# A change to a kernel

A Trainium2 kernel in raw Bass. Each change is traced through the code before it is run; then its result is given, and at the end why.

## The inputs

From the reference program:

~~~python
D_MODEL = 1024
BATCH = 1
SEQ = 256
DEPTH = 2
CHUNK = 64
PLE_DIM = 256
EPS = 1e-6
N_EVEN = (DEPTH + 1) // 2
N_ODD = DEPTH // 2
MIX_WIDTH = D_MODEL
A_HEADS = 8
A_HEAD_DIM = MIX_WIDTH // 2 // A_HEADS
A_WIDTH = A_HEADS * A_HEAD_DIM
GMLP_BLOCK = 128
B_WIDTH = MIX_WIDTH - A_WIDTH
CONV_W = 3
AB_IN = 2 * A_WIDTH + 3 * B_WIDTH
C_HEAD_DIM = 128
C_HEADS = D_MODEL // C_HEAD_DIM
C_WIDTH = C_HEADS * C_HEAD_DIM
D_FF = ((8 * D_MODEL // 3 + 127) // 128) * 128
N_EXPERTS = 8
TOP_K = 2
E_FF = 7 * D_MODEL // 2
kernel_name = "hybrid_gmlp_shortconv_hgrn2_moe_trunk"
_drawn_inputs = setup_inputs
def setup_inputs(seed: int = 0) -> dict:
    key = jax.random.key(seed)
    ks = iter(jax.random.split(key, 32))
    f32 = jnp.float32
    def nrm(shape, scale):
        return jax.random.normal(next(ks), shape, f32) * scale
    return {
        "x": nrm((BATCH, SEQ, D_MODEL), 1.0),
        "p": nrm((DEPTH, BATCH, SEQ, PLE_DIM), 1.0),
        "norm_g": 1.0 + nrm((DEPTH, 4, D_MODEL), 0.1),
        "w_in_ab": nrm((N_EVEN, D_MODEL, AB_IN), D_MODEL ** -0.5),
        "a_ln_g": 1.0 + nrm((N_EVEN, A_WIDTH), 0.1),
        "a_ln_b": nrm((N_EVEN, A_WIDTH), 0.1),
        "a_ws": nrm((N_EVEN, A_HEADS, GMLP_BLOCK, GMLP_BLOCK), GMLP_BLOCK ** -0.5),
        "a_bs": 1.0 + nrm((N_EVEN, A_HEADS, GMLP_BLOCK), 0.1),
        "b_conv": nrm((N_EVEN, CONV_W, B_WIDTH), CONV_W ** -0.5),
        "w_out_ab": nrm((N_EVEN, MIX_WIDTH, D_MODEL), MIX_WIDTH ** -0.5),
        "ffn_w_gu": nrm((N_EVEN, D_MODEL, 2 * D_FF), D_MODEL ** -0.5),
        "ffn_w_down": nrm((N_EVEN, D_FF, D_MODEL), D_FF ** -0.5),
        "w_in_c": nrm((N_ODD, D_MODEL, 4 * C_WIDTH), D_MODEL ** -0.5),
        "lb_param": nrm((DEPTH, C_WIDTH), 0.5),
        "c_onorm_g": 1.0 + nrm((N_ODD, C_WIDTH), 0.1),
        "w_out_c": nrm((N_ODD, C_WIDTH, D_MODEL), C_WIDTH ** -0.5),
        "w_router": nrm((N_ODD, D_MODEL, N_EXPERTS), D_MODEL ** -0.5),
        "b_router": nrm((N_ODD, N_EXPERTS), 0.01),
        "e_w_gu": nrm((N_ODD, N_EXPERTS, D_MODEL, 2 * E_FF), D_MODEL ** -0.5),
        "e_w_down": nrm((N_ODD, N_EXPERTS, E_FF, D_MODEL), E_FF ** -0.5),
        "ple_w_proj": nrm((DEPTH, PLE_DIM, D_MODEL), PLE_DIM ** -0.5),
        "ple_w_gate": nrm((DEPTH, D_MODEL, D_MODEL), D_MODEL ** -0.5),
    }
def setup_inputs(seed=0):
    import zlib
    import numpy as np
    out = dict(_drawn_inputs(seed))
    spreads = {}
    factors = {}
    for name, (base, spread) in spreads.items():
        noise = np.random.default_rng([zlib.crc32(name.encode()), seed]).standard_normal(out[name].shape)
        drawn = base * np.exp(spread * noise) if base else spread * noise
        out[name] = __import__('jax').numpy.asarray(drawn.astype(out[name].dtype))
    for name, factor in factors.items():
        out[name] = (out[name] * factor).astype(out[name].dtype)
    return out
~~~

## The kernel

This version passes the check below. Parts that the changes do not touch are left out, as marked.

~~~python
from contextlib import ExitStack
import concourse.bass as bass
from concourse import mybir
ALU = mybir.AluOpType
ACT = mybir.ActivationFunctionType
AXX = mybir.AxisListType.X
F32 = mybir.dt.float32
F32R = mybir.dt.float32r
BF16 = mybir.dt.bfloat16
I32 = mybir.dt.int32
U8 = mybir.dt.uint8
P = 128
RING = 6
RAW = 3
GW = 2048
HW = GW // 2
N = 512
EPS = 1e-6
V_N00, V_N02, V_N10, V_N12, V_LB0, V_LB1, V_ABS, V_CONV, V_COLS = 0, 8, 16, 24, 32, 40, 48, 56, 68
def trunk(nc, x_d, pT_d, columns_d, norm_g, w_in_ab, a_ln_g, a_ln_b, wsT_d, w_out_ab, ffn_w_gu,
          ffn_w_down, w_in_c, c_onorm_g, w_out_c, w_router, b_router, e_w_gu, e_w_down,
          ple_w_proj, ple_w_gate, out_d):
    _, SEQ, D = x_d.shape
    T = SEQ // P
    KT = D // P
    HK = KT // 2
    FF = ffn_w_down.shape[1]
    FB = FF // 256
    E = e_w_down.shape[1]
    EF = e_w_down.shape[2]
    EU = EF // N
    ITEM = 6 * EU
    XTRA = T * P * 2 // (P + 1)
    ITEMS = E + XTRA
# ... lines 35 to 43 left out
    G_MOE = G_OUTC + 4
    assert G_MOE % RING == 0 and ITEM % RING == 0 and G_MOE % RAW == 0
    with ExitStack() as ctx:
        def sb(name, shape, dt=F32):
            return ctx.enter_context(nc.sbuf_tensor(name, shape, dt))
# ... lines 49 to 51 left out
        w_hi = sb("w_hi", [P, RING, GW], F32R)
        w_lo = sb("w_lo", [P, RING, GW], F32R)
        x = sb("x", [P, T, D])
        xn = sb("xn", [P, T, D])
        xT_hi = sb("xT_hi", [P, KT, SEQ], F32R)
        xT_lo = sb("xT_lo", [P, KT, SEQ], F32R)
        gain = sb("gain", [P, D])
        hT_hi = sb("hT_hi", [P, N], F32R)
        hT_lo = sb("hT_lo", [P, N], F32R)
        SC = sb("SC", [P, 9 * 1024 + 8])
        ident = sb("ident", [P, P])
        ones = sb("ones", [P, P])
        before = sb("before", [P, P])
        iota_c = sb("iota_c", [P, P])
        seg = sb("seg", [P, 7, P], U8)
# ... lines 67 to 74 stand in the diff
        lbc = sb("lbc", [P, 4, HEADS])
        rt = sb("rt", [P, 384])
        tab = sb("tab", [P, 2, T, ITEMS + 2])
        selT = sb("selT", [P, T, P], F32R)
        cur = sb("cur", [P, 2, T])
        itab = sb("itab", [1, 8], I32)
        PS = ctx.enter_context(nc.psum_tensor("PS", [P, 8, N], F32))
        def area(k, n=1):
            return SC[:, 1024 * k:1024 * (k + n)]
        wr = SC[:, 1024:1024 + KT * E].rearrange("p (k e) -> p k e", k=KT)
# ... lines 85 to 94 left out
        ybT = area(7).rearrange("p (k s) -> p k s", k=HK)
        uu = xn[:, 0, :].rearrange("p (t n) -> p t n", t=T)
# ... lines 97 to 103 stand in the diff
        pgate = area(6, 2).rearrange("p (t c n) -> p t c n", t=T, c=2)
        qT = area(0, 2).rearrange("p (h s) -> p h s", h=HEADS)
        kT = area(2, 2).rearrange("p (h s) -> p h s", h=HEADS)
        attn = area(4, 2).rearrange("p (h t n) -> p h t n", h=HEADS, t=T)
        attx = area(6).rearrange("p (h n) -> p h n", h=HEADS)
        iv = area(7, 2).rearrange("p (t n) -> p t n", t=T)
# ... lines 110 to 116 left out
        acc = area(0, 2).rearrange("p (t n) -> p t n", t=T)
        ye_hi, ye_lo = xT_hi[:, :, P:2 * P], xT_lo[:, :, P:2 * P]
        sel = SC[:, 4 * 1024:4 * 1024 + T * P].rearrange("p (t c) -> p t c", t=T)
        x_full = [sem(f"x_full{t}") for t in range(T)]
        raw_full = [(sem(f"raw_full{i}a"), sem(f"raw_full{i}b")) for i in range(RING)]
        hi_done, lo_done, used = sem("hi_done"), sem("lo_done"), sem("used")
        gain_full, gain_free = sem("gain_full"), sem("gain_free")
# ... lines 124 to 126 left out
        s_wsE, s_wr = sem("wsT_ready"), sem("wr_split")
        xT_psum, xT_act, xT_ready = sem("xT_psum"), sem("xT_act"), sem("xT_ready")
# ... lines 129 to 131 left out
        x_ready, y_half = sem("x_ready"), sem("y_half")
# ... lines 133 to 137 left out
        silu_done, h_ready, cur_step = sem("silu_done"), sem("h_ready"), sem("cur_step")
        hT_psum, hT_act, hT_ready = sem("hT_psum"), sem("hT_act"), sem("hT_ready")
        pT_act, pT_ready = sem("pT_act"), sem("pT_ready")
        gate_act = sem("gate_act")
# ... lines 142 to 148 left out
        lg_done, lg_max, lg_exp, sel_cnt, cnt_done, table_ready = (
            sem("lg_done"), sem("lg_max"), sem("lg_exp"), sem("sel_cnt"), sem("cnt_done"), sem("table_ready"))
        sel_ready, tsel_psum, selT_ready = sem("sel_ready"), sem("tsel_psum"), sem("selT_ready")
        gat_done, xg_act, xg_ready = sem("gathered"), sem("xg_act"), sem("xg_ready")
        ye_act, ye_ready, sc_done, acc_done = sem("ye_act"), sem("ye_ready"), sem("scattered"), sem("acc_done")
        dve_step, pool_step = sem("dve_step"), sem("pool_step")
        stored = sem("stored")
# ... lines 156 to 161 left out
        def raw_count(g, turns):
            if g < G_MOE:
                return turns * (16 * RING // RAW) + 16 * (g // RAW + 1)
            return turns * 16 + 16 * ((g - G_MOE) // RING + 1 + (G_MOE // RAW if g % RING < RAW else 0))
# ... lines 166 to 172 stand in the diff
            return 2 * (stage * T + t) + c + 1
        def rstd(n, t):
            return ss[:, 6 + t:7 + t] if n == 0 else lbc[:, 2, 2 * (n - 1) + t:2 * (n - 1) + t + 1]
        def y_rstd(t):
            return lbc[:, 2, 6 + t:7 + t]
        block = ctx.enter_context(nc.Block())
        @block.sync
        def _(sp):
            def load(g, src, turns=0, first=False):
                back = RAW if g < G_MOE or first else RING
                for s in range(2):
                    part = slice(s * HW, (s + 1) * HW)
                    if g >= RAW:
                        sp.wait_ge(lo_done, turns * 2 * RING + (2 * (g - back) + s + 1))
                    sp.dma_start(raw_part(g, s), src[:, part]).then_inc(raw_full[raw_slot(g)][s], 16)
            sp.dma_start(x[:, 0, :], x_d[0, 0:P, :]).then_inc(x_full[0], 16)
            sp.dma_start(vcol[:, :], columns_d).then_inc(columns_full, 16)
# ... lines 190 to 211 left out
            def load_proj(layer, g, turns=0):
                load(g, ple_w_proj[layer].rearrange("(p r) n -> p (r n)", p=P), turns)
# ... lines 214 to 228 left out
            def unit_gu(g, e, u, turns, first=False):
                for q in range(4):
                    if first and q == RAW:
                        sp.wait_ge(o_ready, T)
                    src = e_w_gu[bass.ds(e, 1), bass.ds(u * 4 + q, 1), :, :]
                    load(g + q, src.rearrange("e g p n -> p (e g n)"), turns, first and q < RAW)
            def unit_down(g, e, u, turns):
                for j in range(2):
                    src = dn[bass.ds(e, 1), bass.ds(u * (N * D) + j * 256 * D, 256 * D)]
                    load(g + j, src.rearrange("e (p m) -> p (e m)", p=P), turns)
            def load_item(i, e, following):
                with sp.Fori(0, EU - 1) as u:
                    unit_gu(G_MOE + 4, e, u + 1, i * EU + u)
                    unit_down(G_MOE + 8, e, u, i * EU + u)
                if following is not None:
# ... lines 244 to 251 stand in the diff
                load_item(i, i, i + 1)
            sp.wait_ge(table_ready, 1)
            last_item = sp.value_load(itab[0:1, 0:1], min_val=E - 1, max_val=ITEMS - 1)
# ... lines 255 to 258 left out
                    load_item(i, e, following)
            e = sp.value_load(itab[0:1, bass.ds(last_item - (E - 2), 1)], min_val=0, max_val=E - 1)
# ... lines 261 to 269 stand in the diff
            def step(ins):
                count[0] += 1
                ins.then_inc(pool_step, 1)
                pool.wait_ge(pool_step, count[0])
# ... lines 274 to 280 left out
            pool.iota(iota_c[:, :].bitcast(I32), pattern=[[1, P]], base=0, channel_multiplier=0).then_inc(seg_in, 1)
            pool.iota(rt[:, 0:P].bitcast(I32), pattern=[[0, P]], base=0, channel_multiplier=1).then_inc(seg_in, 1)
            pool.wait_ge(lo_done, 2)
            pool.dma_start(wr[:, :, :], w_router).then_inc(router_full, 16)
# ... lines 285 to 302 left out
        def _(pe):
            def split_matmul(out, a_hi, a_lo, b_hi, b_lo, start, stop):
                pe.matmul(out, a_hi, b_hi, start=start, stop=False, skip_group_check=True)
                pe.matmul(out, a_lo, b_hi, start=False, stop=False, skip_group_check=True)
                return pe.matmul(out, a_hi, b_lo, start=False, stop=stop, skip_group_check=True)
            banks_of = ((0, 1), (2, 3), (4, 5), (6, 7), (4, 6), (5, 7), (4, 1), (5, 2))
            OUT, OUT_FINAL = 4, 6
# ... lines 310 to 346 left out
            def turn_x(stage, t, final=False):
                for b in range(2):
                    pe.wait_ge(x_ready, x_count(stage, t, b))
                    turn_half(x, t, b, final)
# ... lines 351 to 458 left out
            def proj_half(layer, g, kk, turns=0):
                pe.wait_ge(lo_done, turns * 2 * RING + (2 * g + kk + 1))
                for c in range(2):
                    for t in range(T):
                        a_hi, a_lo = (v[:, kk * T + t, :] for v in pT_split[layer])
                        w = slice(kk * D + c * N, kk * D + (c + 1) * N)
                        m = split_matmul(PS[:, embed_banks[layer][2 * c + t], :], a_hi, a_lo,
                                         w_hi[:, g % RING, w], w_lo[:, g % RING, w], kk == 0, kk == 1)
                m.then_inc(used, 1)
            def ple_gate(g, stage, xt, following, final, turns=0):
                pair = OUT_FINAL if final else OUT
                tile_by_tile([(g + j, pair + j // 2, j % 2, j % 2 == 0, j % 2 == 1) for j in range(4)],
                             xt, [lambda: turn_x(stage, 1, final)] + following, True, turns)
# ... lines 472 to 531 left out
            for t in range(T):
                for hd in range(HEADS):
                    o = PS[:, 2 * t + hd // 4, (hd % 4) * P:(hd % 4 + 1) * P]
                    m = pe.matmul(o, attn[:, hd, t, :], iv[:, t, hd * HD:(hd + 1) * HD], start=True, stop=(t == 0),
                                  skip_group_check=True)
                    if t == 1:
                        m = pe.matmul(o, attx[:, hd, :], iv[:, 0, hd * HD:(hd + 1) * HD], start=False, stop=True,
                                      skip_group_check=True)
# ... lines 540 to 544 left out
            turn_o(0)
            tile_by_tile([(G_OUTC + n, OUT + n // 2, n % 2, n % 2 == 0, n % 2 == 1) for n in range(4)], 4 * T,
# ... lines 547 to 559 stand in the diff
            pe.matmul(PS[:, 1, 0:E], before[:, :], chosen[:, 0, :], start=True, stop=True, skip_group_check=True)
            pe.matmul(PS[:, 1, E:2 * E], before[:, :], chosen[:, 1, :], start=True, stop=False, skip_group_check=True)
            pe.matmul(PS[:, 1, E:2 * E], ones[:, :], chosen[:, 0, :], start=False, stop=True, skip_group_check=True)
            pe.matmul(PS[:, 1, 2 * E:3 * E], ones[:, :], chosen[:, 0, :], start=True, stop=False, skip_group_check=True)
            pe.matmul(PS[:, 1, 2 * E:3 * E], ones[:, :], chosen[:, 1, :], start=False, stop=True,
                      skip_group_check=True).then_inc(cnt_done, 1)
# ... lines 566 to 575 left out
            def scatter(base=0):
                for t in range(T):
                    for c in range(2):
                        o, q = PS[:, (4, base)[t] + c, :], slice(HK * c, HK * (c + 1))
                        pe.matmul(o, selT[:, t, :], ye_hi[:, q, :], start=True, stop=False, skip_group_check=True)
                        m = pe.matmul(o, selT[:, t, :], ye_lo[:, q, :], start=False, stop=True, skip_group_check=True)
                    m.then_inc(sc_done, 1)
# ... lines 583 to 604 left out
            def unit_down(g, n, last, turns):
                pe.wait_ge(hT_ready, n)
                for j in range(2):
                    for r in range(2):
                        pe.wait_ge(lo_done, turns * 2 * RING + (2 * (g + j) + r + 1))
                        for c in range(2):
                            a = slice((j * 2 + r) * P, (j * 2 + r + 1) * P)
                            w = slice(r * D + c * N, r * D + (c + 1) * N)
                            s = (g + j) % RING
# ... lines 614 to 619 stand in the diff
                    pe.wait_ge(sel_ready, i + 2)
                    gather(0)
                pe.wait_ge(ye_ready, i + 1)
# ... lines 623 to 626 left out
                pe.wait_ge(acc_done, i * T + (T + 1))
                clear((4,))
                pe.wait_ge(acc_done, i * T + 2 * T)
                clear((5,))
                with pe.Fori(0, EU - 1) as u:
                    unit_gu(G_MOE + 4, i * EU + u)
                    unit_down(G_MOE + 8, i * EU + u + (FB + 1), False, i * EU + u)
# ... lines 634 to 643 stand in the diff
                    unit_gu(G_MOE + ITEM - 2, i * EU, i * 2 + 4)
                    unit_down(G_MOE + ITEM + 2, i * EU + (FB + EU), True, i * EU)
            pe.wait_ge(xn_ready, T)
            pe.wait_ge(sel_ready, 1)
# ... lines 648 to 663 stand in the diff
                for s in range(2):
                    part = slice(s * HW, (s + 1) * HW)
                    if g >= RING:
                        act.wait_ge(used, turns * 2 * RING + (2 * (g - RING) + s + 1))
                    act.wait_ge(raw_full[raw_slot(g)][s], raw_count(g, turns))
                    act.activation(w_hi[:, g % RING, part], raw_part(g, s), ACT.Copy).then_inc(hi_done, 1)
            def product(g, turns=0):
                act.wait_ge(used, turns * 2 * RING + 2 * g)
            def his(a, b):
                for g in range(a, b):
                    hi(g)
            def xT_half(t, n, v, b, final=False):
                act.wait_ge(xT_psum, 2 * T * n + 2 * t + b + 1)
                for j in range(HK):
                    kt, src = HK * b + j, PS[:, tile_bank(t, final) + b, j * P:(j + 1) * P]
                    m = act.activation(xT_hi[:, kt, t * P:(t + 1) * P], src, ACT.Copy,
                                       scale=1.0 if v is None else vcol[:, v + kt:v + kt + 1])
                m.then_inc(xT_act, 1)
            def xT(t, n, v, final=False):
                for b in range(2):
                    xT_half(t, n, v, b, final)
# ... lines 685 to 703 left out
            for t in range(T):
# ... lines 705 to 711 stand in the diff
            product(G_AB + 2)
# ... lines 713 to 720 left out
            act.activation(cT[:, :, 2:SEQ + 2], PS[:, 2:4, :].rearrange("p b (k s) -> p (b k) s", k=2),
                           ACT.Copy).then_inc(cT_ready, 1)
# ... lines 723 to 725 left out
            act.activation(xT_hi[:, HK:KT, :], ybT, ACT.Copy).then_inc(yb_act, 1)
# ... lines 727 to 774 left out
            def pT(n):
                act.wait_ge(p_full, 16 * n)
                act.activation(pT_split[n - 1][0], pT_in.rearrange("p (k c) -> p k c", c=P), ACT.Copy).then_inc(pT_act, 1)
            def gate(t, c, final=False):
                act.activation(pgate[:, t, c, :], PS[:, tile_bank(t, final) + c, :], ACT.Sigmoid).then_inc(gate_act, 1)
            product(G_PLE0 - 2)
            pT(1)
            for c in range(2):
                act.wait_ge(y_half, Y_FFN + c + 1)
                square_psum(0, c)
            act.wait_ge(y_half, Y_FFN + 3)
# ... lines 786 to 844 left out
            def scale_x(t):
                act.wait_ge(rstd_ready, 3 * T + t + 1)
                act.activation(xn[:, t, :], x[:, t, :], ACT.Copy, scale=rstd(3, t)).then_inc(xn_ready, 1)
            for c in range(2):
                act.wait_ge(y_half, Y_OUTC + c + 1)
# ... lines 850 to 868 stand in the diff
                    for j in range(HK):
                        k = HK * b + j
                        m = act.activation(xT_hi[:, k, 0:P], PS[:, 6 + b, j * P:(j + 1) * P], ACT.Copy,
                                           scale=vcol[:, V_N12 + k:V_N12 + k + 1])
# ... lines 873 to 881 stand in the diff
            def item(i, last):
# ... lines 883 to 890 left out
                act.wait_ge(sc_done, i * T + T)
                act.activation(selT[:, :, :], PS[:, 3, 0:T * P].rearrange("p (t c) -> p t c", t=T),
                               ACT.Copy).then_inc(selT_ready, 1)
                def unit(u, end):
# ... lines 895 to 902 left out
                    hT(i * EU + u + (FB + 2), 2)
# ... lines 904 to 931 stand in the diff
            count = [0]
            def emit(ins):
                count[0] += 1
                ins.then_inc(dve_step, 1)
            def settle():
                dve.wait_ge(dve_step, count[0])
            def step(ins):
                emit(ins)
                settle()
            def lo(g, turns=0):
                for s in range(2):
                    part = slice(s * HW, (s + 1) * HW)
                    dve.wait_ge(hi_done, turns * 2 * RING + (2 * g + s + 1))
                    dve.tensor_tensor(w_lo[:, g % RING, part], raw_part(g, s), w_hi[:, g % RING, part].bitcast(F32),
                                      ALU.subtract).then_inc(lo_done, 1)
            def los(a, b):
                for g in range(a, b):
                    lo(g)
# ... lines 950 to 965 left out
            def norm_x(n, t):
                dve.wait_ge(ss_ready, T * n + t + 1)
                step(dve.tensor_scalar(nr[:, 0, t:t + 1], ss[:, 4 + t:5 + t], EPS, None, ALU.add))
                root(t, rstd(n, t))
                dve.sem_inc(rstd_ready, 1)
            def weigh_y(t, c, gains, src):
                dve.wait_ge(gain_full, 16 * gains)
                m = dve.tensor_tensor(yg[t][:, c, :], src, gain[:, c * N:(c + 1) * N], ALU.mult)
                emit(m)
                if t == T - 1 and c == 1 and gains < 5:
                    settle()
                    dve.sem_inc(gain_free, 1)
            def weigh_psum(t, c, gains):
                dve.wait_ge(y_squared, 2 * T * {1: 0, 2: 1, 4: 2}[gains] + 2 * t + c + 1)
                weigh_y(t, c, gains, PS[:, 4 + 2 * t + c, :])
            def stats_y(k, t):
                dve.wait_ge(y_squared, 2 * T * k + 2 * t + 2)
                step(dve.tensor_scalar(nr[:, 0, t:t + 1], ss[:, t:t + 1], ss[:, T + t:T + t + 1], EPS, ALU.add, ALU.add))
                root(t, y_rstd(t))
            def add_y(stage, t):
                for c in range(2):
                    xc = x[:, t, c * N:(c + 1) * N]
                    dve.scalar_tensor_tensor(out=xc, in0=yg[t][:, c, :], scalar=y_rstd(t), in1=xc,
                                             op0=ALU.mult, op1=ALU.add).then_inc(x_ready, 1)
            def xT_half(t, n, v, b, final=False):
                dve.wait_ge(xT_act, 2 * T * n + 2 * t + b + 1)
                for j in range(HK):
                    kt, src = HK * b + j, PS[:, tile_bank(t, final) + b, j * P:(j + 1) * P]
# ... lines 994 to 999 left out
                m.then_inc(xT_ready, 1)
            def xT(t, n, v, final=False):
                for b in range(2):
                    xT_half(t, n, v, b, final)
# ... lines 1004 to 1015 left out
            step(dve.tensor_tensor(lbc[:, 2, :], l0, lbc[:, 0, :], ALU.subtract))
# ... lines 1017 to 1023 stand in the diff
            ii, ir, cmp = iota_c[:, :].bitcast(I32), rt[:, 0:P].bitcast(I32), rt[:, P:2 * P]
# ... lines 1025 to 1141 left out
            def pT(n):
                dve.wait_ge(pT_act, n)
# ... lines 1144 to 1155 stand in the diff
                weigh_psum(0, c, 2)
            stats_y(1, 0)
            add_y(1, 0)
            dve.wait_ge(y_half, Y_FFN + 3)
            weigh_psum(1, 0, 2)
            dve.wait_ge(used, 2 * G_PLE0)
# ... lines 1162 to 1239 left out
            for c in range(2):
                dve.wait_ge(y_half, Y_OUTC + c + 1)
                weigh_psum(0, c, 4)
            stats_y(2, 0)
# ... lines 1244 to 1255 stand in the diff
            mx, rank = rt[:, 64:64 + T], rt[:, 80:80 + T * E]
            later = rt[:, 256:256 + E * E].rearrange("p (a b) -> p a b", a=E)
# ... lines 1258 to 1261 left out
            def by_row(v):
                return v.unsqueeze(2).broadcast_to([P, E, E])
# ... lines 1264 to 1275 stand in the diff
                                   ALU.subtract))
            dve.sem_inc(lg_max, 1)
# ... lines 1278 to 1282 left out
            step(dve.tensor_tensor(above, above, same, ALU.add))
            step(dve.tensor_reduce(rank.rearrange(tE, t=T), above, AXX, ALU.add))
# ... lines 1285 to 1316 stand in the diff
            step(dve.tensor_scalar(head[:, 0:1], head[:, 0:1], float(E - 1), None, ALU.add))
            step(dve.memset(head[:, 1:2], float(E - 1)))
# ... lines 1319 to 1326 left out
                    step(m)
            step(dve.tensor_scalar(tab[:, 0, :, E + 1:E + 1 + XTRA], tab[:, 0, :, E + 1:E + 1 + XTRA], -float(P), None, ALU.add))
# ... lines 1329 to 1343 stand in the diff
            def output(n):
                dve.wait_ge(ye_act, n)
                dve.tensor_tensor(ye_lo, PS[:, 4:6, :].rearrange("p b (k c) -> p (b k) c", k=HK), ye_hi.bitcast(F32),
                                  ALU.subtract).then_inc(ye_ready, 1)
            def add_tile(i, t, base):
                dve.wait_ge(sc_done, i * T + (t + 1))
                b = (4, base)[t]
                dve.scalar_tensor_tensor(out=acc[:, t, :], in0=PS[:, b:b + 2, :].rearrange("p b n -> p (b n)"),
                                         scalar=cur[:, 1, t:t + 1], in1=acc[:, t, :], op0=ALU.mult,
                                         op1=ALU.add).then_inc(acc_done, 1)
            def gates_of(i, steps):
                dve.tensor_copy(cur[:, 1, :].unsqueeze(2), tab[:, 1, :, bass.ds(i, 1)]).then_inc(cur_step, 1)
                dve.wait_ge(cur_step, steps)
                dve.wait_ge(acc_done, i * T + T)
# ... lines 1358 to 1361 left out
            def item(i, last):
# ... lines 1363 to 1369 left out
                def unit(u, end):
# ... lines 1371 to 1376 left out
                    lo(G_MOE + 14, i * EU + u)
                    hT(i * EU + u + (FB + 2), 2)
# ... lines 1379 to 1390 stand in the diff
                select(i + 2)
                dve.wait_ge(cur_step, i * 2 + 2)
# ... lines 1393 to 1412 stand in the diff
_LAID_OUT = ["x", "pT", "columns", "norm_g", "w_in_ab", "a_ln_g", "a_ln_b", "a_wsT", "w_out_ab", "ffn_w_gu",
             "ffn_w_down", "w_in_c", "c_onorm_g", "w_out_c", "w_router", "b_router", "e_w_gu", "e_w_down",
# ... lines 1415 to 1450 left out
~~~

## The check

Each version is built for the chip and then run in the instruction-level simulator with its race detector on. The run must end, and the outputs must be finite and agree with the reference within bounds. A version can fail by a data race, a semaphore race, a deadlock, NaN or inf, wrong values, a read of memory that it has not written, or a refusal by the build. The simulator fills memory that was never written with NaN and refuses most reads of bytes that still belong to an earlier tile. The race detector takes semaphore waits and drains, with what follows from them, as order. Queue order serves between TensorE's matmuls and transposes, except in the row-tile case below; on another engine it does not order a compute instruction's write after an earlier compute instruction's read, whatever the distance. It also counts as data races, when nothing orders them, two engines on one PSUM bank and 32-partition quadrant, reads included; two matmuls from different row tiles of one tiling mode into one bank and quadrant; and two Pool instructions in which different Q7 cores both read or both write the same 16 partitions, the cores being counted from each operand's start partition. A wait on an engine's compute instruction covers its earlier compute instructions. Most reads of SBUF or PSUM bytes last written under another tensor's name are refused, padding included.

## Change 1, to the kernel above

~~~diff
--- before.py
+++ after.py
@@ -67,8 +67,8 @@
         zeros = sb("zeros", [P, N], BF16)
         junk = sb("junk", [P, T * D], BF16)
         vcol = sb("vcol", [P, V_COLS])
-        wr_hi = sb("wr_hi", [P, KT, E], F32R)
-        wr_lo = sb("wr_lo", [P, KT, E], F32R)
+        wr_split = sb("wr_split", [P, KT, 2 * E], F32R)
+        wr_hi, wr_lo = wr_split[:, :, 0:E], wr_split[:, :, E:2 * E]
         br = sb("br", [P, E])
         ss = sb("ss", [P, 8])
         nr = sb("nr", [P, 3, 16])
@@ -97,7 +97,7 @@
         ya = xn[:, 1, :].rearrange("p (t n) -> p t n", t=T)
         yg = (area(5).rearrange("p (c n) -> p c n", c=2), area(8).rearrange("p (c n) -> p c n", c=2))
         pT_split = ((xT_hi[:, HK:KT, P:2 * P], xT_lo[:, HK:KT, P:2 * P]),
-                    (xT_hi[:, 0:HK, P:2 * P], xT_lo[:, 0:HK, P:2 * P]))
+                    (xT_hi[:, HK:KT, 0:P], xT_lo[:, HK:KT, 0:P]))
         sg = junk[:, :].bitcast(F32)[:, 0:N]
         hh = junk[:, :].bitcast(F32)[:, N:2 * N]
         pT_in = SC[:, 4 * 1024 + 512:5 * 1024]
@@ -166,7 +166,7 @@
         def tile_bank(t, final):
             return 4 - 3 * t if final else 4 + 2 * t
         embed_banks = ((0, 1, 2, 3), (0, 3, 6, 7))
-        Y_OUT, Y_FFN, Y_PLE0, Y_OUTC, Y_PLE1 = 0, 2, 5, 7, 9
+        Y_OUT, Y_FFN, Y_PLE0, Y_OUTC, Y_MOE, Y_PLE1 = 0, 2, 5, 7, 9, 10
         ROOT = D ** -0.5
         assert ROOT == 2.0 ** -5
         def x_count(stage, t, c):
@@ -244,8 +244,8 @@
                     unit_gu(G_MOE + ITEM - 2, following, 0, i * EU)
                     unit_down(G_MOE + ITEM + 2, e, EU - 1, i * EU)
                 else:
-                    load_proj(1, G_MOE + ITEM - 2, i * EU)
-                    unit_down(G_MOE + ITEM - 1, e, EU - 1, i * EU)
+                    unit_down(G_MOE + ITEM - 2, e, EU - 1, i * EU)
+                    load_proj(1, G_MOE + ITEM, i * EU)
             unit_gu(G_MOE, 0, 0, 0, True)
             sp.wait_ge(x_ready, x_count(3, T - 1, 1))
             with sp.Fori(0, E - 1) as i:
@@ -261,9 +261,11 @@
             load_item(last_item, e, None)
             load_gate(1, G_MOE + 1, last_item * EU + EU)
             for t in range(T):
-                sp.wait_ge(x_ready, x_count(5, t, 1))
-                sp.dma_start(out_d[0, t * P:(t + 1) * P, :], x[:, t, :]).then_inc(stored, 16)
-            sp.wait_ge(stored, 16 * T)
+                for c in range(2):
+                    sp.wait_ge(x_ready, x_count(5, t, c))
+                    sp.dma_start(out_d[0, t * P:(t + 1) * P, c * N:(c + 1) * N],
+                                 x[:, t, c * N:(c + 1) * N]).then_inc(stored, 16)
+            sp.wait_ge(stored, 32 * T)
         @block.gpsimd
         def _(pool):
             count = [0]
@@ -547,13 +549,17 @@
                          [lambda: turn_o(1), lambda: turn_x(3, 0)], True)
             pe.wait_ge(s_wr, 2)
             for t in range(T):
+                tok = slice(t * P, (t + 1) * P)
                 if t:
                     turn_x(3, t)
-                pe.wait_ge(xT_ready, 2 * (5 * T + t + 1))
                 for k in range(KT):
-                    tok = slice(t * P, (t + 1) * P)
-                    m = split_matmul(PS[:, 0, t * E:(t + 1) * E], xT_hi[:, k, tok], xT_lo[:, k, tok],
-                                     wr_hi[:, k, :], wr_lo[:, k, :], k == 0, k == KT - 1)
+                    if k % HK == 0:
+                        pe.wait_ge(xT_ready, 2 * (5 * T + t) + k // HK + 1)
+                    o = 2 * E * t
+                    pe.matmul(PS[:, 0, o:o + 2 * E], xT_hi[:, k, tok], wr_split[:, k, :],
+                              start=(k == 0), stop=False, skip_group_check=True)
+                    m = pe.matmul(PS[:, 0, o:o + E], xT_lo[:, k, tok], wr_hi[:, k, :],
+                                  start=False, stop=(k == KT - 1), skip_group_check=True)
             m.then_inc(lg_done, 1)
             pe.wait_ge(sel_cnt, 1)
             chosen = rt[:, 0:2 * E].rearrange("p (t e) -> p t e", t=T)
@@ -614,6 +620,20 @@
                             m = split_matmul(PS[:, 4 + c, :], hT_hi[:, a], hT_lo[:, a],
                                              w_hi[:, s, w], w_lo[:, s, w], False, last and j == 1 and r == 1)
                         m.then_inc(used, 1)
+            def last_down(g, n, turns):
+                pe.wait_ge(hT_ready, n)
+                for j, r, c in ((0, 0, 0), (0, 0, 1), (0, 1, 0), (0, 1, 1), (1, 0, 0), (1, 1, 0), (1, 0, 1), (1, 1, 1)):
+                    if c == 0:
+                        pe.wait_ge(lo_done, turns * 2 * RING + (2 * (g + j) + r + 1))
+                    a = slice((j * 2 + r) * P, (j * 2 + r + 1) * P)
+                    w = slice(r * D + c * N, r * D + (c + 1) * N)
+                    s = (g + j) % RING
+                    m = split_matmul(PS[:, 4 + c, :], hT_hi[:, a], hT_lo[:, a], w_hi[:, s, w], w_lo[:, s, w],
+                                     False, j == 1 and r == 1)
+                    if c == 1:
+                        m.then_inc(used, 1)
+                    elif j == 1 and r == 1:
+                        m.then_inc(y_half, 1)
             def item(i, last):
                 unit_turn(i * EU + (FB + 1))
                 if not last:
@@ -634,10 +654,7 @@
                     unit_turn(i * EU + u + (FB + 2))
                 if last:
                     pe.wait_ge(selT_ready, i + 2)
-                    pe.wait_ge(pT_ready, 2)
-                    for kk in range(2):
-                        proj_half(1, G_MOE + ITEM - 2, kk, i * EU)
-                    unit_down(G_MOE + ITEM - 1, i * EU + (FB + EU), True, i * EU)
+                    last_down(G_MOE + ITEM - 2, i * EU + (FB + EU), i * EU)
                 else:
                     pe.wait_ge(selT_ready, i + 2)
                     turn_sel()
@@ -648,16 +665,29 @@
             gather(0)
             gather(1)
             turn_sel()
+            unit_gu(G_MOE, 0, 2)
             pe.wait_ge(table_ready, 1)
             last_item = pe.value_load(itab[0:1, 0:1], min_val=E - 1, max_val=ITEMS - 1)
-            unit_gu(G_MOE, 0, 2)
             with pe.Fori(0, last_item) as i:
                 item(i, False)
             item(last_item, True)
-            pe.wait_ge(ye_ready, last_item + 2)
-            scatter(1)
+            for t, c in ((0, 0), (0, 1), (1, 0), (1, 1)):
+                if t == 0:
+                    pe.wait_ge(ye_ready, last_item + (c + 2))
+                o, q = PS[:, (4, 1)[t] + c, :], slice(HK * c, HK * (c + 1))
+                pe.matmul(o, selT[:, t, :], ye_hi[:, q, :], start=True, stop=False, skip_group_check=True)
+                pe.matmul(o, selT[:, t, :], ye_lo[:, q, :], start=False, stop=True,
+                          skip_group_check=True).then_inc(sc_done, 1)
+            pe.wait_ge(pT_ready, 2)
+            for kk in range(2):
+                proj_half(1, G_MOE, kk, last_item * EU + EU)
             turn_x(4, 0, True)
-            ple_gate(G_MOE + 1, 4, 6 * T, [], True, last_item * EU + EU)
+            for t in range(T):
+                for j in range(4):
+                    if t == 0 and j == 2:
+                        turn_x(4, 1, True)
+                    seg(G_MOE + 1 + j, OUT_FINAL + j // 2, j % 2, t, j % 2 == 0, j % 2 == 1, 6 * T, j % 2 == 1,
+                        last_item * EU + EU)
         @block.scalar
         def _(act):
             def hi(g, turns=0):
@@ -705,7 +735,7 @@
                 square_x(t)
             his(2, 4)
             act.wait_ge(router_full, 32)
-            act.activation(wr_hi[:, :, :], wr[:, :, :], ACT.Copy).then_inc(s_wr, 1)
+            act.activation(wr_hi, wr[:, :, :], ACT.Copy).then_inc(s_wr, 1)
             act.wait_ge(exp_ask, 1)
             act.activation(lbc[:, 0:2, :], lbc[:, 2:4, :], ACT.Exp).then_inc(exp_done, 1)
             his(4, 7)
@@ -850,19 +880,20 @@
                 square_psum(0, c)
             act.wait_ge(x_ready, x_count(3, 0, 1))
             square_x(0)
+            hi(74)
             xT(0, 5, V_N12)
-            his(74, 76)
             for c in range(2):
                 product(G_OUTC + 2 + 2 * c)
                 square_psum(1, c)
-            act.wait_ge(x_ready, x_count(3, 1, 1))
+            scale_x(0)
+            xT_half(1, 5, V_N12, 0)
+            xT_half(1, 5, V_N12, 1)
             square_x(1)
-            xT(1, 5, V_N12)
-            for t in range(T):
-                scale_x(t)
-            his(76, 78)
+            hi(75)
+            scale_x(1)
             act.wait_ge(lg_max, 1)
             act.activation(rt[:, 2 * E:4 * E], rt[:, 4 * E:6 * E], ACT.Exp).then_inc(lg_exp, 1)
+            hi(76)
             def xg(n):
                 for b in range(2):
                     act.wait_ge(gat_done, n * 2 + (b - 1))
@@ -873,9 +904,9 @@
                     m.then_inc(xg_act, 1)
             def unit_silu():
                 act.activation(sg, PS[:, 0, :], ACT.Silu).then_inc(silu_done, 1)
+            act.activation(sg[:, 0:1], ones[:, 0:1], ACT.Silu)
             xg(1)
-            act.wait_ge(table_ready, 1)
-            last_item = act.value_load(itab[0:1, 0:1], min_val=E - 1, max_val=ITEMS - 1)
+            hi(77)
             def output(g, turns):
                 product(g, turns)
                 act.activation(ye_hi, PS[:, 4:6, :].rearrange("p b (k c) -> p (b k) c", k=HK), ACT.Copy).then_inc(ye_act, 1)
@@ -904,28 +935,44 @@
                     hi(G_MOE + 15, i * EU + u)
                 with act.Fori(0, EU - 2) as u:
                     unit(u, False)
+                unit(EU - 2, not last)
                 if last:
                     pT(2)
-                unit(EU - 2, not last)
-                for q in ((4,) if last else (4, 5, 6)):
-                    hi(G_MOE + ITEM + q, i * EU)
+                else:
+                    for q in (4, 5, 6):
+                        hi(G_MOE + ITEM + q, i * EU)
             hi(G_MOE + 6)
             product(G_MOE + 4)
+            act.wait_ge(table_ready, 1)
+            last_item = act.value_load(itab[0:1, 0:1], min_val=E - 1, max_val=ITEMS - 1)
             with act.Fori(0, last_item) as i:
                 item(i, False)
             item(last_item, True)
-            output(G_MOE + 1, last_item * EU + EU)
-            for t in range(T):
-                act.wait_ge(acc_done, last_item * T + (2 * T + t + 1))
+            ended = last_item * EU + EU
+            for c in range(2):
+                if c == 0:
+                    act.wait_ge(y_half, Y_MOE + 1)
+                else:
+                    product(G_MOE, ended)
+                act.activation(ye_hi[:, HK * c:HK * (c + 1), :],
+                               PS[:, 4 + c, :].rearrange("p (k c) -> p k c", k=HK), ACT.Copy).then_inc(ye_act, 1)
+            def square_acc(t):
                 for c in range(2):
+                    act.wait_ge(acc_done, last_item * T + (2 * T + 2 * t + c + 1))
                     square_y(t, c, acc[:, t, c * N:(c + 1) * N])
-            for t in range(T):
-                xT(t, 6, None, True)
+            square_acc(0)
+            hi(G_MOE + 4, ended)
+            xT_half(0, 6, None, 0, True)
+            product(G_MOE + 1, ended)
+            xT_half(0, 6, None, 1, True)
+            square_acc(1)
             for c in range(2):
                 act.wait_ge(y_half, Y_PLE1 + c + 1)
                 gate(0, c, True)
+                if c == 0:
+                    xT(1, 6, None, True)
             for c in range(2):
-                product(G_MOE + 3 + 2 * c, last_item * EU + EU)
+                product(G_MOE + 3 + 2 * c, ended)
                 gate(1, c, True)
         @block.vector
         def _(dve):
@@ -1017,7 +1064,7 @@
             step(dve.tensor_tensor(lbc[:, 3, :], l1, lbc[:, 0, :], ALU.subtract))
             dve.sem_inc(exp_ask, 1)
             dve.wait_ge(s_wr, 1)
-            dve.tensor_tensor(wr_lo[:, :, :], wr[:, :, :], wr_hi[:, :, :].bitcast(F32), ALU.subtract).then_inc(s_wr, 1)
+            dve.tensor_tensor(wr_lo, wr[:, :, :], wr_hi.bitcast(F32), ALU.subtract).then_inc(s_wr, 1)
             dve.wait_ge(ws_full, 16)
             dve.memset(wsT[64:P, :, 0:64], 0.0).then_inc(s_wsE, 1)
             dve.wait_ge(seg_in, 2)
@@ -1144,12 +1191,14 @@
                 up, low = pT_split[n - 1]
                 dve.tensor_tensor(low, pT_in.rearrange("p (k c) -> p k c", c=P), up.bitcast(F32),
                                   ALU.subtract).then_inc(pT_ready, 1)
+            def embed_half(n, t, c):
+                g, xc = pgate[:, t, c, :], x[:, t, c * N:(c + 1) * N]
+                dve.wait_ge(gate_act, 2 * T * n + 2 * t + c + 1)
+                step(dve.tensor_tensor(g, g, PS[:, embed_banks[n][2 * c + t], :], ALU.mult))
+                dve.tensor_tensor(xc, xc, g, ALU.add).then_inc(x_ready, 1)
             def embed(n, t):
                 for c in range(2):
-                    g, xc = pgate[:, t, c, :], x[:, t, c * N:(c + 1) * N]
-                    dve.wait_ge(gate_act, 2 * T * n + 2 * t + c + 1)
-                    step(dve.tensor_tensor(g, g, PS[:, embed_banks[n][2 * c + t], :], ALU.mult))
-                    dve.tensor_tensor(xc, xc, g, ALU.add).then_inc(x_ready, 1)
+                    embed_half(n, t, c)
             pT(1)
             for c in range(2):
                 dve.wait_ge(y_half, Y_FFN + c + 1)
@@ -1244,12 +1293,12 @@
             add_y(3, 0)
             xT(0, 5, V_N12)
             norm_x(3, 0)
-            los(74, 76)
             for c in range(2):
                 dve.wait_ge(used, 2 * (G_OUTC + 2 + 2 * c))
                 weigh_psum(1, c, 4)
             stats_y(2, 1)
             add_y(3, 1)
+            lo(74)
             xT(1, 5, V_N12)
             norm_x(3, 1)
             chosen, ex, lm, lg = (rt[:, k * T * E:(k + 1) * T * E] for k in range(4))
@@ -1264,12 +1313,18 @@
             def by_col(v):
                 return v.unsqueeze(1).broadcast_to([P, E, E])
             step(dve.tensor_tensor(later, by_col(iota_c[:, 0:E]), by_row(iota_c[:, 0:E]), ALU.is_lt))
-            los(76, 78)
             dve.wait_ge(lg_done, 1)
             tE = "p (t e) -> p t e"
             for t in range(T):
-                emit(dve.scalar_tensor_tensor(out=lg[:, t * E:(t + 1) * E], in0=PS[:, 0, t * E:(t + 1) * E],
+                o = 2 * E * t
+                emit(dve.scalar_tensor_tensor(out=lg[:, t * E:(t + 1) * E], in0=PS[:, 0, o:o + E],
                                               scalar=rstd(3, t), in1=br[:, :], op0=ALU.mult, op1=ALU.add))
+            settle()
+            for t in range(T):
+                o = 2 * E * t + E
+                emit(dve.scalar_tensor_tensor(out=lg[:, t * E:(t + 1) * E], in0=PS[:, 0, o:o + E],
+                                              scalar=rstd(3, t), in1=lg[:, t * E:(t + 1) * E], op0=ALU.mult,
+                                              op1=ALU.add))
             settle()
             step(dve.tensor_reduce(mx, lg.rearrange(tE, t=T), AXX, ALU.max))
             step(dve.tensor_tensor(lm.rearrange(tE, t=T), lg.rearrange(tE, t=T), mx.unsqueeze(2).broadcast_to([P, T, E]),
@@ -1285,32 +1340,45 @@
             step(dve.tensor_scalar(chosen, rank, 2.0, None, ALU.is_lt))
             dve.sem_inc(sel_cnt, 1)
             gates = rt[:, 320:320 + T * E]
+            slot = rt[:, 96:96 + T * E]
+            emit(dve.memset(tab[:, 0, :, :], -1.0))
+            emit(dve.memset(tab[:, 1, :, :], 0.0))
+            dve.wait_ge(cnt_done, 1)
+            step(dve.scalar_tensor_tensor(out=slot, in0=PS[:, 1, 0:T * E], scalar=1.0, in1=chosen, op0=ALU.add, op1=ALU.mult))
+            step(dve.tensor_scalar(slot, slot, -1.0, None, ALU.add))
+            for t in range(T):
+                m = dve.tensor_scalar(sel[:, t, :], iota_c[:, :], slot[:, t * E:t * E + 1], None, ALU.is_equal)
+            m.then_inc(sel_ready, 1)
+            over, place, one, tmp = (rt[:, 336 + k * E:336 + (k + 1) * E] for k in range(4))
+            step(dve.tensor_scalar(over, PS[:, 1, T * E:(T + 1) * E], float(P), None, ALU.is_gt))
+            lo(75)
+            step(dve.tensor_copy(tab[:, 0, :, 1:E + 1], slot.rearrange(tE, t=T)))
+            def select(col):
+                dve.tensor_copy(cur[:, 0, :].unsqueeze(2), tab[:, 0, :, bass.ds(col, 1)]).then_inc(cur_step, 1)
+            def compare():
+                for t in range(T):
+                    m = dve.tensor_scalar(sel[:, t, :], iota_c[:, :], cur[:, 0, t:t + 1], None, ALU.is_equal)
+                m.then_inc(sel_ready, 1)
+            def xg(n):
+                for b in range(2):
+                    dve.wait_ge(xg_act, n * 2 + (b - 1))
+                    for j in range(HK):
+                        k = HK * b + j
+                        m = dve.scalar_tensor_tensor(out=xT_lo[:, k, 0:P], in0=PS[:, 6 + b, j * P:(j + 1) * P],
+                                                     scalar=vcol[:, V_N12 + k:V_N12 + k + 1],
+                                                     in1=xT_hi[:, k, 0:P].bitcast(F32), op0=ALU.mult, op1=ALU.subtract)
+                    m.then_inc(xg_ready, 1)
+            select(1)
+            xg(1)
+            lo(76)
             dve.wait_ge(lg_exp, 1)
             step(dve.tensor_tensor(ex, ex, chosen, ALU.mult))
             step(dve.tensor_reduce(mx, ex.rearrange(tE, t=T), AXX, ALU.add))
             step(dve.reciprocal(mx, mx))
             step(dve.tensor_tensor(gates.rearrange(tE, t=T), ex.rearrange(tE, t=T), mx.unsqueeze(2).broadcast_to([P, T, E]),
                                    ALU.mult))
-            slot = rt[:, 96:96 + T * E]
-            step(dve.memset(tab[:, 0, :, :], -1.0))
-            step(dve.memset(tab[:, 1, :, :], 0.0))
-            dve.wait_ge(cnt_done, 1)
-            step(dve.scalar_tensor_tensor(out=slot, in0=PS[:, 1, 0:T * E], scalar=1.0, in1=chosen, op0=ALU.add, op1=ALU.mult))
-            step(dve.tensor_scalar(slot, slot, -1.0, None, ALU.add))
-            step(dve.tensor_copy(tab[:, 0, :, 1:E + 1], slot.rearrange(tE, t=T)))
-            dve.tensor_copy(tab[:, 1, :, 1:E + 1], gates.rearrange(tE, t=T))
-            def select(col):
-                dve.tensor_copy(cur[:, 0, :].unsqueeze(2), tab[:, 0, :, bass.ds(col, 1)]).then_inc(cur_step, 1)
-            def compare():
-                for t in range(T):
-                    m = dve.tensor_scalar(sel[:, t, :], iota_c[:, :], cur[:, 0, t:t + 1], None, ALU.is_equal)
-                m.then_inc(sel_ready, 1)
-            select(1)
-            dve.wait_ge(cur_step, 1)
-            compare()
-            over, place, one, tmp = (rt[:, 336 + k * E:336 + (k + 1) * E] for k in range(4))
+            step(dve.tensor_copy(tab[:, 1, :, 1:E + 1], gates.rearrange(tE, t=T)))
             head = rt[:, 368:368 + 2 + XTRA]
-            step(dve.tensor_scalar(over, PS[:, 1, T * E:(T + 1) * E], float(P), None, ALU.is_gt))
             step(dve.tensor_tensor(pair, later, by_col(over), ALU.mult))
             step(dve.tensor_reduce(place, pair, AXX, ALU.add))
             step(dve.tensor_reduce(head[:, 0:1], over, AXX, ALU.add))
@@ -1329,15 +1397,7 @@
             dve.tensor_copy(itab[0:1, 0:2 + XTRA], head[0:1, :]).then_inc(table_ready, 1)
             dve.wait_ge(table_ready, 1)
             last_item = dve.value_load(itab[0:1, 0:1], min_val=E - 1, max_val=ITEMS - 1)
-            def xg(n):
-                for b in range(2):
-                    dve.wait_ge(xg_act, n * 2 + (b - 1))
-                    for j in range(HK):
-                        k = HK * b + j
-                        m = dve.scalar_tensor_tensor(out=xT_lo[:, k, 0:P], in0=PS[:, 6 + b, j * P:(j + 1) * P],
-                                                     scalar=vcol[:, V_N12 + k:V_N12 + k + 1],
-                                                     in1=xT_hi[:, k, 0:P].bitcast(F32), op0=ALU.mult, op1=ALU.subtract)
-                    m.then_inc(xg_ready, 1)
+            lo(77)
             def unit_hidden(n):
                 dve.wait_ge(silu_done, n)
                 dve.tensor_tensor(hh, sg, PS[:, 1, :], ALU.mult).then_inc(h_ready, 1)
@@ -1379,12 +1439,12 @@
                     lo(G_MOE + 15, i * EU + u)
                 with dve.Fori(0, EU - 2) as u:
                     unit(u, False)
+                unit(EU - 2, not last)
                 if last:
                     pT(2)
-                unit(EU - 2, not last)
-                for q in ((4,) if last else (4, 5, 6)):
-                    lo(G_MOE + ITEM + q, i * EU)
-            xg(1)
+                else:
+                    for q in (4, 5, 6):
+                        lo(G_MOE + ITEM + q, i * EU)
             lo(G_MOE + 6)
             with dve.Fori(0, last_item) as i:
                 dve.wait_ge(tsel_psum, i + 1)
@@ -1393,20 +1453,35 @@
                 compare()
                 item(i, False)
             item(last_item, True)
-            output(last_item + 2)
             gates_of(last_item + 1, last_item * 2 + 3)
-            for t in range(T):
-                add_tile(last_item + 1, t, 1)
-                dve.wait_ge(acc_done, last_item * T + (2 * T + t + 1))
+            for c in range(2):
+                dve.wait_ge(ye_act, last_item + (c + 2))
+                dve.tensor_tensor(ye_lo[:, HK * c:HK * (c + 1), :], PS[:, 4 + c, :].rearrange("p (k c) -> p k c", k=HK),
+                                  ye_hi[:, HK * c:HK * (c + 1), :].bitcast(F32), ALU.subtract).then_inc(ye_ready, 1)
+            def add_acc(t):
                 for c in range(2):
+                    dve.wait_ge(sc_done, last_item * T + (T + 2 * t + c + 1))
+                    part = acc[:, t, c * N:(c + 1) * N]
+                    dve.scalar_tensor_tensor(out=part, in0=PS[:, (4, 1)[t] + c, :], scalar=cur[:, 1, t:t + 1], in1=part,
+                                             op0=ALU.mult, op1=ALU.add).then_inc(acc_done, 1)
+            def weigh_acc(t):
+                for c in range(2):
+                    dve.wait_ge(acc_done, last_item * T + (2 * T + 2 * t + c + 1))
                     weigh_y(t, c, 5, acc[:, t, c * N:(c + 1) * N])
-                if t == 1:
-                    xT(0, 6, None, True)
-                stats_y(3, t)
-                add_y(4, t)
+            add_acc(0)
+            weigh_acc(0)
+            stats_y(3, 0)
+            add_y(4, 0)
+            add_acc(1)
+            xT(0, 6, None, True)
+            weigh_acc(1)
+            stats_y(3, 1)
+            add_y(4, 1)
+            lo(G_MOE + 4, last_item * EU + EU)
+            embed_half(1, 0, 0)
             xT(1, 6, None, True)
-            for t in range(T):
-                embed(1, t)
+            embed_half(1, 0, 1)
+            embed(1, 1)
 _INS = ["x", "p", "norm_g", "w_in_ab", "a_ln_g", "a_ln_b", "a_ws", "a_bs", "b_conv", "w_out_ab", "ffn_w_gu",
         "ffn_w_down", "w_in_c", "lb_param", "c_onorm_g", "w_out_c", "w_router", "b_router", "e_w_gu", "e_w_down",
         "ple_w_proj", "ple_w_gate"]
~~~

### Trace

1. Hunks in order.
 - `wr_hi`/`wr_lo` become slices of one `wr_split` [P,8,16].
 - `pT_split[1]` moves to xT[:, 4:8, 0:128].
 - `Y_MOE`=9 is added and `Y_PLE1` becomes 10.
 - SP: the last down blocks load before the projection, and the output is stored in halves (`stored` 64).
 - PE: router with 16 columns, `last_down`, early `unit_gu`, a split final scatter, and projection and gate at the end.
 - ACT: `hi(74..77)` spread out, `scale_x` earlier, a dummy Silu, a later `value_load`, and a halved tail.
 - DVE: `wr_lo` operands, `embed_half`, logits in two parts, `sel` taken straight from `slot`, `xg(1)` early, `lo` spread, and a halved tail.

2. Router operand. ACT writes `wr_hi` and DVE writes `wr_lo`, each with an increment of `s_wr`. PE waits `s_wr` 2, so all 16 columns exist. Footprint: 2*8*8*4 = 512 bytes before, 8*16*4 = 512 after.

3. Router sums. For t=0 the first matmul has start at k=0 and fills columns 0:16. The second adds `xT_lo*wr_hi` to 0:8. For t=1, o=16, its start clears the bank's bits. Does that hurt t=0? Its group is finished, and the Trainium skill's PSUM page says bits are cleared, not data. DVE adds A*rstd+br, settles, then adds B*rstd. The same three products result.

4. xT waits: `2*(5*T+t)+k//HK+1` gives 21, 22 and 23, 24, matching the two `xT_ready` increments per tile.

5. The removed ACT wait on `x_count(3,1,1)`. `square_x(1)` now follows both `xT_half(1,...)`, which wait for `xT_psum` 23 and 24. PE increments those after `turn_x` waited `x_count(3,1,b)`. The order is transitive.

6. Can `hi(74)` ahead of `xT(0,...)` block? It needs `used` from block 68. PE's remaining W_out work waits for DVE's `add_y(3,0)` at most; it needs ACT's xT only in the router. `lo(74)` follows `hi(74)`. `scale_x(0)` needs `norm_x(3,0)`, which precedes every DVE wait for tile 1. No cycle.

7. Routing on DVE. The two `tab` memsets are emitted, and the next `step` settles on the total count, so they precede the copies. `sel` compares against `slot[:, t*E]`, expert 0, which is table column 1, the same value as `select(1)` gives. `cur_step` still gets 1 from `select(1)`; item 0's wait at 2 needs both selects. Later `step` calls cover the first write of `cur`.

8. PE's `unit_gu(G_MOE,0,2)` no longer waits `table_ready`. Could it write bank 1 while DVE reads it? The `over` read is a `step` before `xg(1)`, and `unit_gu` takes `xg_ready` 2, incremented after it. With G_MOE=72, blocks 72 to 75 need `lo(75)`, issued before `xg(1)`. `lo(76)` and `lo(77)` follow, with ACT's `hi(76)` after `lg_max` and `hi(77)` after `xg(1)`. ACT's `hi(78)` needs block 72 used. No circle forms.

9. The dummy Silu writes `sg[:, 0:1]` from `ones`. Earlier junk writes by `square_x(1)` are ordered through `ss_ready`, `rstd_ready` and `scale_x(1)`. The next Silu follows gate-up work that depends on `xg_act`.

10. Block numbers, EU=7, ITEM=42. The last u=5 uses gate-up +34..37 and down +38, +39. Then come last down +40, +41, projection +42 (G_MOE with `ended` turns) and gate +43..46. SP, ACT, PE and DVE agree. `last_down` increments `used` at (0,0,1), (0,1,1), (1,0,1), (1,1,1): four. The y_half increment at (1,1,0) is the tenth. The later gate waits are 11 and 12.

11. `pT(2)` now writes xT columns 0:128, where gathered tokens sat. It follows `unit(EU-2)`, whose `hT` waits for the last turn, behind the last unit's gate-up matmuls. It is then overwritten by `xT_half(0,6,None,1,True)`, kt 4 to 7. `product(G_MOE+1, ended)` precedes that and means both projection halves are finished. Half 0 touches kt 0 to 3 only.

12. Final output. ACT reads bank 4 after y_half 10 while PE writes bank 5, then bank 5 after `product(G_MOE, ended)`. `ye_act` goes to last+2 and last+3, as DVE waits. PE writes bank 4 after `ye_ready` last+2 and bank 5 after last+3. `sc_done` starts at last*T+T and `acc_done` at last*T+2T; the four steps of each match `2*t+c+1`. `gates_of` now comes first: its write of `cur[:,1]` follows the earlier `add_tile` through PE's wait for `acc_done` and the later hT turns.

13. Tail banks: projection 0,3,6,7; x turns 4,5 and 1,2; gates likewise. `turn_x(4,1)` waits for x_ready, behind `add_acc(1)`. DVE's `xT(0,...)` needs ACT, which needs `acc_done` of tile 0 and the projection, both already issued. ACT's `square_acc(1)` needs `add_acc(1)`, placed before `xT(0)` on DVE. `gate(0,0)` comes before ACT's `xT(1)`, and DVE's `embed_half(1,0,0)` before its own. PE's j=3 needs `lo(G_MOE+4, ended)`, behind `add_y(4,1)`. The waits chain forward. The body of `seg` is left out.

14. `hi`/`lo(G_MOE+4, ended)` now run after `weigh_acc`, and `lo` is not ordered before `gate(0,0)` writes the first half of area 6. Does raw slot 4 lie in areas 5, 6 or 8? The definition of `raw_part` is left out. Were the slot there, this would race; the printed lines do not show it.

15. Stores: each half waits `x_count(5,t,c)`, the DVE order (0,0), (0,1), (1,0), (1,1). 4*16 = 64 = 32*T.

16. No printed line gives a fault. The riskiest printed access is projection 1's operand in xT columns 0:128, closed by `product(G_MOE + 1, ended)`. The late raw read of step 14 remains the main doubt, as a possible data race. The forecast is a pass.

Verdict before the run: it passes the check (chance of passing: 69 in 100).

### Result

The version failed with a data race.

~~~text
RaceCondition: Single-core race (core 0)
WRITE(SC) without proper synchronization with prior op WRITE(SC) that updates raw_full4a to 912, but this WRITE only waited on raw_full4a >= 896. The prior op is SDMA packets on HWDGE queue of SP (qSPDynamicHW) engines 0,1,2,3,4,5,6,7,8,9,10,11,12,13,14,15 (#827 on engine 0).
Prior Instruction I-1133 :  SP DMACopy wait:S[lo_done]>=R[SP_tmp_1130] out=[dt.float32@SC_set+5120:[[9224, 128], [1, 1024]]] in=[dt.float32@in_ple_w_gate_set+1835008:[[2048, 128], [1, 1024]]] queue=qSPDynamicHW mode=Copy oob_is_err=True cce_op=AluOpType.bypass single_packet=False ant_dge_precooked=True  update:S[raw_full4a]+=16
Current Instruction I-6849 : DVE TensorTensor wait:S[gain_full]>=80 out=[dt.float32@SC_set+5120:[[9224, 128], [1, 512]]] in=[dt.float32@SC_set:[[9224, 128], [1, 512]], dt.float32@gain_set:[[1024, 128], [1, 512]]] op=AluOpType.mult  update:S[dve_step]++1
~~~

## Trying a fix

Step 14 found it. `SC` element 5120 is area 5: the DMA raising `raw_full4a` to 912 fills it with gate block `G_MOE + 4`; `weigh_acc(0)`, having `gain_full` 80 but only 896, overwrites it. The split must precede `ye_ready`, whose return through `sc_done` also orders its read.

~~~diff
--- before.py
+++ after.py
@@ -950,4 +950,5 @@
             item(last_item, True)
             ended = last_item * EU + EU
+            hi(G_MOE + 4, ended)
             for c in range(2):
                 if c == 0:
@@ -962,5 +963,4 @@
                     square_y(t, c, acc[:, t, c * N:(c + 1) * N])
             square_acc(0)
-            hi(G_MOE + 4, ended)
             xT_half(0, 6, None, 0, True)
             product(G_MOE + 1, ended)
@@ -1454,4 +1454,5 @@
                 item(i, False)
             item(last_item, True)
+            lo(G_MOE + 4, last_item * EU + EU)
             gates_of(last_item + 1, last_item * 2 + 3)
             for c in range(2):
@@ -1478,5 +1479,4 @@
             stats_y(3, 1)
             add_y(4, 1)
-            lo(G_MOE + 4, last_item * EU + EU)
             embed_half(1, 0, 0)
             xT(1, 6, None, True)
~~~

`lo` now precedes the final `ye_ready`, so `sc_done` covers the raw read before area 5 is written, and `y_half` does so before `gate(0, 0)` writes area 6. `hi` needs only the first `last_down` block used, which needs nothing later from ACT or DVE, so no cycle forms and no count changes. A second fault in the reordered routing or tail, resting on left-out lines, is the remaining risk; a pass is likely. Chance of passing: 84 in 100.

The patched version passed the check.

The run confirms that draining the slot before the tail cures the fault; the patched version was not run on a chip. "The split must precede `ye_ready`" is too strong: ahead of `weigh_acc(0)`, with a `lo_done` wait after it, would do. "`hi` needs only the first `last_down` block used" omits its `raw_full` waits. The change's later placement of this split is given up, and the last scatter now waits behind it.

## Why change 1 failed

The deciding rule is the check's: a DMA's write and an engine's write of the same bytes need an order between them, carried by semaphore waits and drains, with what follows from them, directly or through other engines. Before the change, the `(4,)` split inside `item(last_item, True)` put the fill and both raw reads ahead of the tail's write.

A chip can be harmed. By the code, y landing on the filled slot spoils the weights before `lo` reads them, and a fill landing between the multiply and `add_y` spoils y.

The trace in hindsight. Step 14 found the moved `hi`/`lo(G_MOE+4, ended)` and asked the right question, then dropped it: "the printed lines do not show it". Its wording is also too strong for `hi`: on DVE `lo` follows `weigh_acc`, but on ACT `hi` follows only `square_acc(0)`, with no wait on `weigh_acc`. Step 16 called it a doubt and forecast a pass.

Printed sizes nearly settle it. `w_hi`, `w_lo`, `x`, `xn`, `xT_hi`, `xT_lo`, `gain`, `hT_hi`, `hT_lo` and `SC` take 176160 bytes per partition. Six separate raw slots add 49152, giving 225312, above the roughly 208 KiB (212992) usable by the SBUF page of the Trainium skill. Some slots must share bytes. The `first and q == RAW` wait on `o_ready` suggests that slots 3 to 5 reuse attention's areas. Three slots need 6144 columns. If they all lie in `SC`, with `acc` in areas 0 and 1 and `sel` and `pT_in` in area 4, they take essentially all of areas 2, 3, 5, 6, 7 and 8.

The removed `(4,)` was in the diff, but its effect of draining slot 4 before the tail was never set down. Step 14's gate overlap is likely a second conflict, which no run showed; in the patched version `lo` also comes before `gate(0, 0)`, by way of `ye_ready` and `y_half`.

To carry over. When a split of a staged block is moved later, list every write to bytes that may alias its raw slot between the old and new places. Where the slot map is not printed, use buffer sizes and live areas to bound where the slot can lie.
